# A change to a kernel

A Trainium2 kernel in Tile. Each change is traced through the code before it is run; then its result is given, and at the end why.

## The inputs

From the reference program:

~~~python
D_MODEL = 2048
BATCH = 1
SEQ = 256
DEPTH = 1
N_BRANCH = 4
BRANCH_WIDTH = D_MODEL // 4
LRU_WIDTH = BRANCH_WIDTH
LRU_BLOCKS = 8
LRU_BLOCK_DIM = LRU_WIDTH // LRU_BLOCKS
LRU_CONV = 4
LRU_C = 8.0
POOL_WIDTH = BRANCH_WIDTH
POOL_WINDOWS = (2, 4, 8, 16)
POOL_GROUPS = 4
POOL_GROUP_DIM = POOL_WIDTH // POOL_GROUPS
SCONV_WIDTH = BRANCH_WIDTH
SCONV_K = 3
ATTN_HEADS = 8
HEAD_DIM = BRANCH_WIDTH // ATTN_HEADS
ATTN_WIDTH = ATTN_HEADS * HEAD_DIM
Q_BLOCK = 128
D_FF = 4 * D_MODEL
EPS = 1e-6
IN_SIZES = (LRU_WIDTH, POOL_WIDTH, 3 * SCONV_WIDTH, 3 * ATTN_WIDTH, ATTN_HEADS, N_BRANCH * D_MODEL)
N_IN = sum(IN_SIZES)
HEAD_DIM_2 = 64
A_HEADS = 8
A_WIDTH = A_HEADS * HEAD_DIM_2
DILATED_PAIRS = ((128, 1), (512, 4), (2048, 16))
B_WIDTH = 512
CONV_WIDTH = 31
C_Q_HEADS = 16
C_KV_HEADS = 2
C_WIDTH = C_Q_HEADS * HEAD_DIM_2
C_WINDOW = 128
MIX_WIDTH = A_WIDTH + B_WIDTH + C_WIDTH
IN_WIDTH = sum(IN_WIDTHS)
D_FF_2 = -(-(8 * D_MODEL) // (3 * 256)) * 256
BLOCK = 128
def setup_inputs(seed=0):
    out = dict(first_inputs(seed))
    for name, value in second_inputs(seed + 1).items():
        if name != "x":
            out[name + "_2"] = value
    return out
def setup_inputs(seed=0):
    import zlib
    import numpy as np
    out = dict(_drawn_inputs(seed))
    spreads = {}
    factors = {'lru_br': 8.0,
     'lru_bi': 8.0,
     'q_norm_g': 4.522,
     'k_norm_g': 4.631,
     'norm1_g_2': 8.0,
     'a_q_g_2': 8.0,
     'a_k_g_2': 8.0,
     'conv_b_2': 26.001,
     'conv_ln_g_2': 45.395,
     'conv_ln_b_2': 43.936,
     'c_q_g_2': 8.0,
     'c_k_g_2': 8.0,
     'c_sinks_2': 129.716,
     'norm2_g_2': 6.291}
    for name, (base, spread) in spreads.items():
        noise = np.random.default_rng([zlib.crc32(name.encode()), seed]).standard_normal(out[name].shape)
        drawn = base * np.exp(spread * noise) if base else spread * noise
        out[name] = __import__('jax').numpy.asarray(drawn.astype(out[name].dtype))
    for name, factor in factors.items():
        out[name] = (out[name] * factor).astype(out[name].dtype)
    return out
~~~

## The kernel

This version passes the check below.

~~~python
from contextlib import ExitStack
import numpy as np
import concourse.bass as bass
import concourse.tile as tile
from concourse import mybir
from concourse._compat import with_exitstack
F32 = mybir.dt.float32
F32R = mybir.dt.float32r
I32 = mybir.dt.int32
AF = mybir.ActivationFunctionType
ALU = mybir.AluOpType
AX = mybir.AxisListType
D = 2048
S = 256
FF1 = 8192
FF2 = 5632
BIG = 1.0e30
AHEAD = 120
RATE1 = 1.6
RATE2 = 1.0
RATE3 = 1.9
EPS = 1e-6
WINDOWS = (2, 4, 8, 16)
PACK = [
    ("g_mix", 16), ("g_mlp", 16), ("g_n1", 16), ("g_n2", 16),
    ("lru_cw", 16), ("lru_cb", 4), ("lru_br", 4), ("lru_bi", 4), ("lru_lam", 4),
    ("pool_scale", 4), ("sconv_w", 12), ("forget_b", 1),
    ("q_g", 1), ("k_g", 1), ("aq_g", 1), ("ak_g", 1), ("cq_g", 1), ("ck_g", 1),
    ("conv_w", 124), ("conv_b", 4), ("ln_g", 4), ("ln_b", 4), ("sinks", 16),
]
CONST = [
    ("ident", 128), ("m0", 128), ("m1", 256), ("ma0", 128), ("ma1", 256), ("mc1", 256),
    ("strip", 32), ("onehot", 8), ("gm", 6), ("cnt", 64),
]
def _offsets(spec):
    out, o = {}, 0
    for n, w in spec:
        out[n] = (o, w)
        o += w
    return out, o
PACK_AT, PACK_W = _offsets(PACK)
CONST_AT, CONST_W = _offsets(CONST)
class Side:
    def __init__(self, rate):
        self.rate, self.credit, self.q = rate, 0.0, []
    def add(self, g):
        self.q.append(g)
        return g
    def step(self, g):
        c = next(g, None)
        if c is None:
            self.q.remove(g)
        return c
    def turn(self):
        self.credit = min(self.credit + self.rate, 2 * self.rate)
        for g in list(self.q):
            if self.credit <= 0:
                break
            self.credit -= self.step(g) or 0.0
    def finish(self, *gens):
        while any(g in self.q for g in gens or list(self.q)):
            for g in list(gens or self.q):
                if g in self.q:
                    self.step(g)
@with_exitstack
def two_blocks(ctx: ExitStack, tc: tile.TileContext, a: dict, out: bass.AP):
    nc = tc.nc
    act, dve, pe, pool = nc.scalar, nc.vector, nc.tensor, nc.gpsimd
    const = ctx.enter_context(tc.tile_pool(name="const", bufs=1))
    big = ctx.enter_context(tc.tile_pool(name="big", bufs=3))
    rawp = ctx.enter_context(tc.tile_pool(name="rawp", bufs=4))
    hip = ctx.enter_context(tc.tile_pool(name="hip", bufs=3))
    lop = ctx.enter_context(tc.tile_pool(name="lop", bufs=3))
    t1 = ctx.enter_context(tc.tile_pool(name="t1", bufs=4))
    tiny = ctx.enter_context(tc.tile_pool(name="tiny", bufs=4))
    mmp = ctx.enter_context(tc.tile_pool(name="mmp", bufs=2, space=bass.MemoryType.PSUM))
    auxp = ctx.enter_context(tc.tile_pool(name="auxp", bufs=2, space=bass.MemoryType.PSUM))
    res = const.tile([128, 16, S], F32, name="res")
    pack = const.tile([128, PACK_W], F32, name="pack")
    con = const.tile([128, CONST_W], F32, name="con")
    ones = const.tile([128, 128], F32, name="ones")
    rb = const.tile([128, S], F32, name="rb")
    sqacc = const.tile([128, S], F32, name="sqacc")
    rc = const.tile([128, 2, 1], F32, name="rc")
    r2 = const.tile([128, 2, 1], F32, name="r2")
    def P(name, i=0, n=None):
        o, w = PACK_AT[name]
        return pack[:, o + i:o + i + (n or 1)]
    def C(name, i=0, n=None):
        o, w = CONST_AT[name]
        return con[:, o + i:o + i + (w if n is None else n)]
    ident = C("ident")
    side = Side(RATE1)
    def aux(shape, name):
        return auxp.tile(shape, F32, tag="aux", name=name)
    def tmp(name="tm"):
        return t1.tile([128, S], F32, tag="tm", name=name)
    def th_tile(name="th"):
        return t1.tile([128, S], F32, tag="th", name=name, bufs=6)
    def load(src, shape, ahead=AHEAD):
        raw = rawp.tile(shape, F32, tag="raw", name="raw")
        hi = hip.tile(shape, F32R, tag="hi", name="hi")
        lo = lop.tile(shape, F32R, tag="lo", name="lo")
        with tc.high_priority(offset=ahead):
            nc.sync.dma_start(out=raw, in_=src)
            act.activation(hi, raw, AF.Copy)
            dve.tensor_sub(lo, raw, hi)
        return hi, lo
    def k_tile(ps, hi, lo, x, first, last, wide):
        if wide:
            if last:
                pe.matmul(ps[:, :S], lo, x[:, :S], start=False, stop=False)
            pe.matmul(ps, hi, x, start=first, stop=last)
            if not last:
                pe.matmul(ps[:, :S], lo, x[:, :S], start=False, stop=False)
        else:
            pe.matmul(ps[:, :S], hi, x[:, :S], start=first, stop=False)
            pe.matmul(ps[:, :S], hi, x[:, S:], start=False, stop=False)
            pe.matmul(ps[:, :S], lo, x[:, :S], start=False, stop=last)
    def group(w, xs, wide, k0=0, ks=None, ps=None, part=(True, True), pre=None, cut=8):
        ks = list(range(16)) if ks is None else ks
        if ps is None:
            ps = mmp.tile([128, 512], F32, tag="mm", name="ps")
        for h in range(0, len(ks), cut):
            kk = ks[h:h + cut]
            n = len(kk)
            hi, lo = pre[h // cut] if pre else load(w[:, k0 + kk[0]:k0 + kk[0] + n], [128, n, 128])
            for i, k in enumerate(kk):
                k_tile(ps, hi[:, i], lo[:, i], xs[:, k], part[0] and h + i == 0, part[1] and h + i == len(ks) - 1, wide)
            side.turn()
        return ps
    def scaled(ps, r, out_ap, wide):
        if wide:
            s = tmp("s")
            act.activation(s, ps[:, S:], AF.Copy)
            dve.tensor_add(s, ps[:, :S], s)
            dve.tensor_mul(out_ap, s, r)
        else:
            dve.tensor_mul(out_ap, ps[:, :S], r)
    def split(dst, k, src):
        act.activation(dst[:, k, :S], src, AF.Copy)
        dve.tensor_sub(dst[:, k, S:], src, dst[:, k, :S])
    def split_scaled(dst, k, src, g, on_act=True):
        if on_act:
            act.activation(dst[:, k, :S], src, AF.Identity, scale=g)
        else:
            dve.tensor_scalar(dst[:, k, :S], src, g, None, op0=ALU.mult)
        dve.scalar_tensor_tensor(dst[:, k, S:], src, g, dst[:, k, :S], op0=ALU.mult, op1=ALU.subtract)
    def rsqrt(v, tile_):
        sh = tile_(I32)
        dve.tensor_scalar(sh, v.bitcast(I32), 1, None, op0=ALU.logical_shift_right)
        y0 = tile_(I32)
        dve.tensor_scalar(y0, sh, -1, 0x5F3759DF, op0=ALU.mult, op1=ALU.add)
        y = y0.bitcast(F32)
        for i in range(3):
            u = tile_(F32)
            dve.tensor_mul(u, y, y)
            dve.scalar_tensor_tensor(u, u, -0.5, v, op0=ALU.mult, op1=ALU.mult)
            z = tile_(F32)
            dve.scalar_tensor_tensor(z, u, 1.5, y, op0=ALU.add, op1=ALU.mult)
            y = z
        return y
    def log1p_exp_neg_abs(z, tile_, got):
        m, e, q = tile_(F32), tile_(F32), tile_(F32)
        dve.scalar_tensor_tensor(m, z, -1.0, z, op0=ALU.mult, op1=ALU.max)
        act.activation(e, m, AF.Exp, scale=-1.0)
        yield 0.35
        dve.tensor_scalar(m, e, 2.0, None, op0=ALU.add)
        dve.reciprocal(m, m)
        yield 2.3
        dve.tensor_mul(e, e, m)
        dve.tensor_mul(q, e, e)
        dve.tensor_scalar(m, q, 1.0 / 19, None, op0=ALU.mult)
        yield 1.0
        for c in (17, 15, 13, 11, 9, 7, 5, 3):
            dve.scalar_tensor_tensor(m, m, 1.0 / c, q, op0=ALU.add, op1=ALU.mult)
            if c % 4 == 3:
                yield 0.7
        dve.scalar_tensor_tensor(m, m, 1.0, e, op0=ALU.add, op1=ALU.mult)
        dve.tensor_scalar(m, m, 2.0, None, op0=ALU.mult)
        got.append(m)
        yield 0.6
    def tiny_rsqrt(v, n):
        return rsqrt(v, lambda dt: tiny.tile([128, 2, n], dt, tag="crs", name="crs", bufs=8))
    def columns(ps, tiles, rhs):
        n = rhs.shape[-1]
        for i, t in enumerate(tiles):
            for h in range(2):
                pe.matmul(ps[:, h, n * i:n * i + n], t[:, 128 * h:128 * h + 128], rhs, start=True, stop=True)
    def inv_rms(sq, width):
        ps = aux([128, 2, 1], "cps")
        columns(ps, [sq], ones[:, 0:1])
        v = tiny.tile([128, 2, 1], F32, tag="cv", name="v")
        dve.tensor_scalar(v, ps, 1.0 / width, EPS, op0=ALU.mult, op1=ALU.add)
        return tiny_rsqrt(v, 1)
    def head_rms(ps, n):
        v = tiny.tile([128, 2, n], F32, tag="hv", name="hv")
        for h in range(2):
            dve.tensor_scalar(v[:, h], ps[:, h], r2[:, h], EPS, op0=ALU.mult, op1=ALU.add)
        y = tiny_rsqrt(v, n)
        o = tiny.tile([128, 2, n], F32, tag="ho", name="ho")
        for h in range(2):
            dve.tensor_scalar(o[:, h], y[:, h], rc[:, h], None, op0=ALU.mult)
        return o
    def spread(c, name):
        pb = aux([128, S], name)
        for h in range(2):
            pe.matmul(pb[:, 128 * h:128 * h + 128], c[:, h].to_broadcast([128, 128]), ident, start=True, stop=True)
        return pb
    def norm():
        y = inv_rms(sqacc, D)
        dve.tensor_copy(rc, y)
        act.activation(rb, spread(y, "pb"), AF.Copy)
        dve.tensor_mul(r2, y, y)
    def square_in(r, first):
        if first:
            act.activation(sqacc, r, AF.Square)
        else:
            q = tmp("q")
            act.activation(q, r, AF.Square)
            dve.tensor_add(sqacc, sqacc, q)
    def residual(j, ps, scale, wide, g, dst, first):
        r = res[:, j]
        dve.scalar_tensor_tensor(r, ps[:, :S], scale, r, op0=ALU.mult, op1=ALU.add)
        if wide:
            dve.scalar_tensor_tensor(r, ps[:, S:], scale, r, op0=ALU.mult, op1=ALU.add)
        if g is not None:
            split_scaled(dst, j, r, g)
            square_in(r, first)
    def head_rows(tiles, pool_, got, there=None):
        n = len(tiles)
        while there is not None and len(there) < n - 2:
            yield 0.0
        ps = aux([2 * n, S], "hps")
        for j, t in enumerate(tiles):
            while there is not None and len(there) <= j:
                yield 0.0
            sq = tmp("sq")
            act.activation(sq, t, AF.Square)
            pe.matmul(ps, C("strip", 16 - 2 * j, 2 * n), sq, start=j == 0, stop=j == n - 1)
            if j % 2:
                yield 0.1
        rows = pool_.tile([2 * n, S], F32, tag=f"hrow{n}", name="hrow")
        act.activation(rows, ps, AF.Copy)
        yield 0.1
        ct = aux([128, 2, 2 * n], "ct")
        for h in range(2):
            pe.transpose(ct[:, h], rows[:, 128 * h:128 * h + 128], ident[0:2 * n, 0:2 * n])
        y = head_rms(ct, 2 * n)
        yield 1.4
        rt = aux([2 * n, S], "rt")
        for h in range(2):
            pe.transpose(rt[:, 128 * h:128 * h + 128], y[:, h], ident)
        act.activation(rows, rt, AF.Copy)
        got.append(rows)
        yield 0.1
    def head_scale(rows, j, pool_):
        ps = aux([128, S], "hsc")
        n = rows.shape[0]
        es = pool_.tile([n, 2, 64], F32, tag="es", name="es", bufs=2)
        pool.tensor_copy(es, ident[0:n, 2 * j:2 * j + 2].unsqueeze(2).to_broadcast([n, 2, 64]))
        pe.matmul(ps, es, rows, start=True, stop=True)
        return ps
    def scale_qk(qt, kt, g, rows, nq, pool_):
        for j in range(nq):
            dve.tensor_mul(qt[j], qt[j], head_scale(rows, j, pool_))
            dve.scalar_tensor_tensor(kt[j], kt[j], g, head_scale(rows, nq + j, pool_), op0=ALU.mult, op1=ALU.mult)
            yield 0.7
    def attn_head(att, h, qt, kt, v, m0, m1, dst, kd, ready, pair, scale=None, init=None, cum=None, sinks=None, pts=None, v_ok=True):
        while not ready():
            yield 0.0
        sc = scale() if scale is not None else None
        cm = cum() if cum is not None else None
        lg = auxp.tile([128, 512], F32, tag="lg", name="lg", bufs=4)
        sl = slice(64 * h, 64 * h + 64)
        seg = (slice(0, 128), slice(128, 384))
        for b in (1, 0):
            n = 128 * b + 128
            pe.matmul(lg[:, seg[b]], qt[sl, 128 * b:128 * b + 128], kt[sl, 0:n], start=True, stop=cm is None)
            if cm is not None:
                pe.matmul(lg[:, seg[b]], cm[0][:, 128 * b:128 * b + 128], cm[1][:, 0:n], start=False, stop=True)
        yield 0.2 if cm is not None else 0.0
        sp = att.tile([128, 384], F32, tag="sp", name="sp", bufs=4)
        mn = tiny.tile([128, 2], F32, tag="mn", name="mn", bufs=6)
        sm = tiny.tile([128, 2], F32, tag="sm", name="sm", bufs=6)
        for b in (1, 0):
            dve.tensor_tensor_reduce(
                sp[:, seg[b]], lg[:, seg[b]], (m0, m1)[b], 1.0 if sc is None else sc[:, b],
                3.0e38 if init is None else init, op0=ALU.add, op1=ALU.min, accum_out=mn[:, b:b + 1])
            act.activation(sp[:, seg[b]], sp[:, seg[b]], AF.Exp, bias=mn[:, b:b + 1], scale=-1.0, accum_out=sm[:, b:b + 1])
        yield 0.85
        if sinks is not None:
            dd = tiny.tile([128, 2], F32, tag="dd", name="dd")
            act.activation(dd, mn, AF.Exp, bias=sinks)
            dve.tensor_add(sm, sm, dd)
        rs = tiny.tile([128, 2], F32, tag="rcp", name="rcp", bufs=6)
        dve.reciprocal(rs, sm)
        for b in range(2):
            dve.tensor_scalar(sp[:, seg[b]], sp[:, seg[b]], rs[:, b:b + 1], None, op0=ALU.mult)
        yield 0.5
        if not pair:
            pair.append(att.tile([128, 2, 384], F32, tag="pts", name="pts", bufs=1 if cum is not None else 2) if pts is None else pts)
        pt = pair[0]
        for i in range(3):
            pe.transpose(lg[:, 128 * i:128 * i + 128], sp[:, 128 * i:128 * i + 128], ident)
        act.activation(pt[:, h], lg[:, 0:384], AF.Copy)
        pair.append(h)
        yield 0.0
        if h:
            while not v_ok or len(pair) < 3:
                yield 0.0
            o = lg[:, 0:S]
            for c0, p0, kb, st, en in ((0, 0, 0, True, True), (128, 128, 0, True, False), (128, 256, 1, False, True)):
                for i in range(2):
                    pe.matmul(o[64 * i:64 * i + 64, c0:c0 + 128], v(i, kb), pt[:, i, p0:p0 + 128], start=st, stop=en)
            split(dst, kd, o)
            yield 0.4
    def moving(w, xs, n):
        ps = [mmp.tile([128, 512], F32, tag="mm", name=f"mv{h}") for h in range(2)]
        for i in range(8):
            hi, lo = load(w[i], [128, 2, n])
            for k in range(2):
                kk = 2 * i + k
                for h in range(2):
                    xh = xs[:, kk, 128 * h:128 * h + 128]
                    xl = xs[:, kk, S + 128 * h:S + 128 * h + 128]
                    pe.matmul(ps[h][:, :n], xh, hi[:, k], start=kk == 0, stop=False)
                    pe.matmul(ps[h][:, :n], xh, lo[:, k], start=False, stop=False)
                    pe.matmul(ps[h][:, :n], xl, hi[:, k], start=False, stop=kk == 15)
            side.turn()
        return ps
    act.dma_start(out=pack, in_=a["pack"])
    wf = []
    for i in range(8):
        nc.sync.dma_start(out=res[:, 2 * i:2 * i + 2], in_=a["xT"][:, 2 * i:2 * i + 2])
        if i % 2 == 0:
            wf.append(load(a["w_f"][0][:, 2 * i:2 * i + 4], [128, 4, 128], 0))
    pool.memset(ones, 1.0)
    xs = big.tile([128, 16, 512], F32R, tag="big", name="xs")
    for k in range(16):
        split_scaled(xs, k, res[:, k], P("g_mix", k), on_act=k % 2 == 1)
    ph = ExitStack()
    ph1 = ph.enter_context(tc.tile_pool(name="ph1", bufs=1))
    def p1(name, dt=F32):
        return ph1.tile([128, S], dt, tag=name, name=name)
    ab = big.tile([128, 18, S], F32, tag="big", name="ab")
    q_t = [ab[:, j] for j in range(4)]
    k_t = [ab[:, 4 + j] for j in range(4)]
    v_t = ab[:, 8:12].rearrange("p (h c) t -> p h (c t)", h=2)
    wri = ab[:, 12:16].rearrange("p a (b c) -> p (a b) c", b=2)
    wpl = ab[:, 16:18].rearrange("p a (b c) -> p (a b) c", b=2)
    ps_f = group(a["w_f"][0], xs, False, pre=wf, cut=4)
    for i in range(8):
        sq2 = ph1.tile([128, 2, S], F32, tag="thr", name="sq2", bufs=2)
        act.activation(sq2, res[:, 2 * i:2 * i + 2], AF.Square)
        if i == 0:
            dve.tensor_add(sqacc, sq2[:, 0], sq2[:, 1])
        else:
            dve.tensor_add(sqacc, sqacc, sq2[:, 0])
            dve.tensor_add(sqacc, sqacc, sq2[:, 1])
    nc.sync.dma_start(out=con, in_=a["con"])
    ps_q = group(a["w_in"][20], xs, False)
    norm()
    cums = []
    def forget_gen():
        z = p1("u")
        scaled(ps_f, rb, z, False)
        dve.tensor_scalar(z, z, P("forget_b"), None, op0=ALU.add)
        yield 0.6
        l1 = []
        yield from log1p_exp_neg_abs(z, lambda dt: ph1.tile([128, S], dt, tag="rs", name="lf", bufs=4), l1)
        dve.scalar_tensor_tensor(z, z, 0.0, l1[0], op0=ALU.min, op1=ALU.subtract)
        yield 0.35
        cum = p1("tt")
        dve.tensor_tensor_scan(cum, ones[:, 0:1].to_broadcast([128, S]), z, 0.0, op0=ALU.mult, op1=ALU.add)
        chi = p1("av", F32R)
        act.activation(chi, cum, AF.Copy)
        dve.tensor_sub(cum, cum, chi)
        yield 0.9
        cl, cr = p1("cl", F32R), p1("cr")
        dve.tensor_scalar(z, chi, C("gm", 0, 1), C("gm", 2, 1), op0=ALU.mult, op1=ALU.add)
        dve.scalar_tensor_tensor(cl, cum, C("gm", 1, 1), z, op0=ALU.mult, op1=ALU.add)
        dve.tensor_scalar(z, chi, C("gm", 3, 1), C("gm", 5, 1), op0=ALU.mult, op1=ALU.add)
        dve.scalar_tensor_tensor(cr, cum, C("gm", 4, 1), z, op0=ALU.mult, op1=ALU.add)
        cums.extend((cl, cr))
        yield 1.1
    gqk = tiny.tile([128, 1], F32, tag="gqk", name="gqk")
    dve.scalar_tensor_tensor(gqk, P("q_g"), -0.125, P("k_g"), op0=ALU.mult, op1=ALU.mult)
    ready, v_ok = [], []
    def qk_gen(pool_, there, ready):
        rows = []
        yield from head_rows(q_t + k_t, pool_, rows, there)
        for c in scale_qk(q_t, k_t, gqk, rows[0], 4, pool_):
            ready.append(1)
            yield c
    there = []
    side.add(forget_gen())
    side.add(qk_gen(ph1, there, ready))
    act.activation(q_t[0], ps_q[:, :S], AF.Copy)
    there.append(0)
    for j in range(1, 8):
        act.activation(q_t[j] if j < 4 else k_t[j - 4], group(a["w_in"][20 + j], xs, False)[:, :S], AF.Copy)
        there.append(j)
    ys = big.tile([128, 16, 512], F32R, tag="big", name="ys")
    def head1(j, h, pair):
        def cum():
            crh = ph1.tile([128, S], F32R, tag="crh", name="crh", bufs=4)
            dve.tensor_scalar(crh, cums[1], C("onehot", 2 * j + h, 1), None, op0=ALU.mult)
            return cums[0], crh
        return attn_head(ph1, h, q_t[j], k_t[j], lambda i, kb: v_t[:, kb, 128 * j + 64 * i:128 * j + 64 * i + 64],
                         C("m0"), C("m1"), ys, 12 + j, lambda: len(ready) > j and cums, pair, cum=cum, v_ok=v_ok)
    for j in range(4):
        pair = []
        for h in range(2):
            side.add(head1(j, h, pair))
    mv = moving(a["w_v"], xs, 512)
    for h in range(2):
        act.activation(v_t[:, h], mv[h], AF.Identity, scale=rc[:, h])
    v_ok.append(1)
    nc.sync.dma_start(out=wri, in_=a["lru_w"])
    nc.sync.dma_start(out=wpl, in_=a["pool_w"])
    sp4 = tiny.tile([128, 4], F32, tag="sp4", name="sp4")
    l4 = []
    for _ in log1p_exp_neg_abs(P("lru_lam", 0, 4), lambda dt: tiny.tile([128, 4], dt, tag="l4", name="l4"), l4):
        pass
    dve.tensor_scalar(sp4, P("lru_lam", 0, 4), -1.0, 0.0, op0=ALU.mult, op1=ALU.max)
    dve.tensor_add(sp4, sp4, l4[0])
    dve.tensor_scalar(sp4, sp4, 4.0, None, op0=ALU.mult)
    sp4n = tiny.tile([128, 4], F32, tag="sp4n", name="sp4n")
    dve.tensor_scalar(sp4n, sp4, -1.0, None, op0=ALU.mult)
    hbr = tiny.tile([128, 8], F32, tag="hbr", name="hbr")
    dve.tensor_scalar(hbr, P("lru_br", 0, 8), 0.5, None, op0=ALU.mult)
    def lru_gen(j, xa):
        u = p1("u")
        act.activation(u, xa[:, 0:S], AF.Identity, scale=P("lru_cw", j), bias=P("lru_cb", j))
        for k in range(1, 4):
            dve.scalar_tensor_tensor(u, xa[:, k:k + S], P("lru_cw", 4 * k + j), u, op0=ALU.mult, op1=ALU.add)
        yield 1.05
        pr = aux([128, 2, S], "pr")
        thr = ph1.tile([128, 2, S], F32, tag="thr", name="thr", bufs=2)
        for i in range(2):
            pe.matmul(pr[:, i], wri[:, 4 * i + j], u, start=True, stop=True)
            act.activation(thr[:, i], pr[:, i], AF.Tanh, scale=0.5, bias=hbr[:, 4 * i + j:4 * i + j + 1])
        tt = p1("tt")
        act.activation(tt, thr[:, 0], AF.Tanh, scale=sp4[:, j:j + 1], bias=sp4[:, j:j + 1])
        av = p1("av")
        act.activation(av, thr[:, 0], AF.Exp, scale=sp4n[:, j:j + 1], bias=sp4n[:, j:j + 1])
        yield 0.05
        dve.scalar_tensor_tensor(u, thr[:, 1], 1.0, u, op0=ALU.add, op1=ALU.mult)
        dve.scalar_tensor_tensor(u, u, 0.5 ** 0.5, tt, op0=ALU.mult, op1=ALU.mult)
        dve.scalar_tensor_tensor(tt, tt, 1.0, tt, op0=ALU.add, op1=ALU.mult)
        yield 1.05
        y = rsqrt(tt, lambda dt: ph1.tile([128, S], dt, tag="rs", name="rs", bufs=4))
        yield 3.4
        dve.tensor_mul(u, u, y)
        dve.tensor_tensor_scan(tt, av, u, 0.0, op0=ALU.mult, op1=ALU.add)
        split(ys, j, tt)
        yield 1.2
    def pool_gen(j, xp):
        win = WINDOWS[j]
        cur, sh = xp, 1
        while sh < win:
            nx = ph1.tile([128, S + 16], F32, tag="pad2", name="nx", bufs=2)
            if 2 * sh < win:
                pool.memset(nx[:, 0:16], 0.0)
            o = 16 if 2 * sh >= win else sh
            dve.tensor_add(nx[:, o:], cur[:, o:], cur[:, o - sh:S + 16 - sh])
            cur, sh = nx, 2 * sh
        yield 0.35 * (j + 1)
        pl = p1("u")
        dve.scalar_tensor_tensor(pl[:, 16:], cur[:, 32:], 1.0 / win, xp[:, 32:], op0=ALU.mult, op1=ALU.subtract)
        dve.tensor_mul(pl[:, :16], cur[:, 16:32], C("cnt", 16 * j, 16))
        dve.tensor_sub(pl[:, :16], pl[:, :16], xp[:, 16:32])
        yield 0.5
        pp = aux([128, S], "pp")
        pe.matmul(pp, wpl[:, j], pl, start=True, stop=True)
        split_scaled(ys, 4 + j, pp, P("pool_scale", j))
        yield 0.35
    def sconv_gen(j, zc, gb):
        cv = p1("u")
        act.activation(cv, zc[:, 0:S], AF.Identity, scale=P("sconv_w", j))
        for k in range(1, 3):
            dve.scalar_tensor_tensor(cv, zc[:, k:k + S], P("sconv_w", 4 * k + j), cv, op0=ALU.mult, op1=ALU.add)
        dve.tensor_mul(cv, cv, gb)
        yield 1.05
        split(ys, 8 + j, cv)
        yield 0.35
    seq = []
    def in_turn(n):
        for i in range(n):
            while len(seq) <= i:
                yield 0.0
            yield from seq[i]
    side.add(in_turn(12))
    for j in range(4):
        xa = ph1.tile([128, S + 3], F32, tag="pad", name="xa", bufs=3)
        pool.memset(xa[:, 0:3], 0.0)
        scaled(group(a["w_in"][j], xs, False), rb, xa[:, 3:], False)
        seq.append(lru_gen(j, xa))
    for j in range(4):
        zc = ph1.tile([128, S + 2], F32, tag="pad", name="zc", bufs=3)
        pool.memset(zc[:, 0:2], 0.0)
        gc = th_tile("gc")
        scaled(group(a["w_in"][12 + j], xs, False), rb, gc, False)
        xc = th_tile("xc")
        scaled(group(a["w_in"][16 + j], xs, False), rb, xc, False)
        dve.tensor_mul(zc[:, 2:], gc, xc)
        gb = th_tile("gb")
        scaled(group(a["w_in"][8 + j], xs, False), rb, gb, False)
        seq.append(sconv_gen(j, zc, gb))
    for j in range(4):
        xp = ph1.tile([128, S + 16], F32, tag="pad", name="xp", bufs=3)
        pool.memset(xp[:, 0:16], 0.0)
        scaled(group(a["w_in"][4 + j], xs, False), rb, xp[:, 16:], False)
        seq.append(pool_gen(j, xp))
    mg = None
    for j in range(16):
        ths = []
        for n in (3, 0, 2, 1):
            g = th_tile()
            scaled(group(a["w_g"][16 * n + j], xs, True), rb, g, True)
            act.activation(g, g, AF.Tanh, scale=0.5)
            ths.append(g)
        if j == 0:
            side.finish()
            ph.close()
            mg = big.tile([128, 16, 512], F32R, tag="big", name="mg")
        for hb in range(2):
            hi, lo = load(a["w_b"][j][:, 8 * hb:8 * hb + 8], [128, 8, 128])
            for i in range(2):
                n = (3, 0, 2, 1)[2 * hb + i]
                pb = auxp.tile([128, S], F32, tag="lg", name="pbr", bufs=4)
                for k in range(4):
                    k_tile(pb, hi[:, 4 * i + k], lo[:, 4 * i + k], ys[:, 4 * n + k], k == 0, k == 3, False)
                g = ths[2 * hb + i]
                dve.scalar_tensor_tensor(g, g, 1.0, pb, op0=ALU.add, op1=ALU.mult)
                if hb or i:
                    dve.tensor_add(ths[0], ths[0], g)
        split(mg, j, ths[0])
    xs = big.tile([128, 16, 512], F32R, tag="big", name="xs1")
    for j in range(16):
        residual(j, group(a["w_out"][j], mg, True), 0.5, True, P("g_mlp", j), xs, j == 0)
    norm()
    def up1(c):
        t = big.tile([128, 16, 512], F32R, tag="big", name="a1")
        for i in range(16):
            u = tmp("uu")
            scaled(group(a["w_up"][16 * c + i], xs, True), rb, u, True)
            dve.scalar_tensor_tensor(u, u, 0.0, u, op0=ALU.max, op1=ALU.mult)
            split(t, i, u)
        return t
    def down1(c, t):
        last = c == 3
        nx = big.tile([128, 16, 512], F32R, tag="big", name="xs2") if last else None
        for j in range(16):
            residual(j, group(a["w_down"][j], t, True, k0=16 * c), 1.0, True, P("g_n1", j) if last else None, nx, j == 0)
        return nx
    ts = {0: up1(0), 1: up1(1)}
    down1(0, ts[0])
    ts[2] = up1(2)
    down1(1, ts[1])
    ts[3] = up1(3)
    down1(2, ts[2])
    xs = down1(3, ts[3])
    norm()
    W2 = a["w_in2"]
    mix = big.tile([128, 16, 512], F32R, tag="big", name="mix")
    ph = ExitStack()
    ph2 = ph.enter_context(tc.tile_pool(name="ph2", bufs=1))
    cwh = ph2.tile([128, 124], F32, name="cwh")
    dve.tensor_scalar(cwh, P("conv_w", 0, 124), 0.5, None, op0=ALU.mult)
    lnh = ph2.tile([128, 8], F32, name="lnh")
    dve.tensor_scalar(lnh, P("ln_g", 0, 8), 0.5, None, op0=ALU.mult)
    onesw = ph2.tile([128, 128], F32, name="onesw")
    pool.memset(onesw, 1.0 / 512)
    nsk = ph2.tile([128, 16], F32, name="nsk")
    dve.tensor_scalar(nsk, P("sinks", 0, 16), -1.0, None, op0=ALU.mult)
    yb = ph2.tile([128, 4, S], F32, name="yb")
    ab = big.tile([128, 31, S], F32, tag="big", name="ab2")
    q_t = [ab[:, j] for j in range(4)]
    k_t = [ab[:, 4 + j] for j in range(4)]
    v_t = ab[:, 8:12].rearrange("p (h c) t -> p h (c t)", h=2)
    cq_t, ckp = ab[:, 12:20], ab[:, 20:22]
    ptx = ph2.tile([128, 3, S], F32, name="ptx")
    pt_t = [x.rearrange("p a t -> p (a t)").rearrange("p (h x) -> p h x", h=2)
            for x in (ab[:, 22:25], ab[:, 25:28], ab[:, 28:31], ptx)]
    side.rate = RATE2
    hps = []
    def conv_gen(j):
        while len(hps) <= j:
            yield 0.0
        hp = hps[j]
        y = yb[:, j]
        act.activation(y, hp[:, 0:S], AF.Identity, scale=cwh[:, j:j + 1], bias=P("conv_b", j))
        for k in range(1, 31):
            dve.scalar_tensor_tensor(y, hp[:, k:k + S], cwh[:, 4 * k + j:4 * k + j + 1], y, op0=ALU.mult, op1=ALU.add)
            if k % 2 == 0:
                yield 0.7
    def ln_gen():
        for j in range(4):
            yield from conv_gen(j)
        mu = aux([128, S], "mu")
        for j in range(4):
            pe.matmul(mu, onesw, yb[:, j], start=j == 0, stop=j == 3)
        yield 0.05
        va = ph2.tile([128, S], F32, name="va")
        for j in range(4):
            dve.tensor_sub(yb[:, j], yb[:, j], mu)
            if j == 0:
                act.activation(va, yb[:, j], AF.Square)
            else:
                q = tmp("vq")
                act.activation(q, yb[:, j], AF.Square)
                dve.tensor_add(va, va, q)
            yield 0.7
        lc = inv_rms(va, 512)
        yield 1.0
        lb = spread(lc, "lb")
        act.activation(va, lb, AF.Copy)
        yield 0.05
        for j in range(4):
            y = yb[:, j]
            dve.tensor_mul(y, y, va)
            act.activation(y, y, AF.Identity, scale=lnh[:, j:j + 1], bias=lnh[:, 4 + j:5 + j])
            th = ph2.tile([128, S], F32, tag="lth", name="lth")
            act.activation(th, y, AF.Tanh)
            dve.scalar_tensor_tensor(y, th, 1.0, y, op0=ALU.add, op1=ALU.mult)
            split(mix, 4 + j, y)
            yield 1.05
    for j in range(4):
        hp = ph2.tile([128, S + 30], F32, tag="hp", name="hp", bufs=4)
        pool.memset(hp[:, 0:30], 0.0)
        th = th_tile("thc")
        scaled(group(W2[16 + j], xs, False), rb, th, False)
        act.activation(th, th, AF.Tanh, scale=0.5)
        bu = th_tile("bu")
        scaled(group(W2[12 + j], xs, False), rb, bu, False)
        dve.scalar_tensor_tensor(hp[:, 30:], th, 1.0, bu, op0=ALU.add, op1=ALU.mult)
        hps.append(hp)
        if j == 0:
            g_conv = side.add(ln_gen())
    gqk = tiny.tile([128, 1], F32, tag="gqk", name="gqk2")
    dve.scalar_tensor_tensor(gqk, P("aq_g"), -0.125, P("ak_g"), op0=ALU.mult, op1=ALU.mult)
    ready, v_ok = [], []
    def head_a(j, h, pair):
        return attn_head(ph2, h, q_t[j], k_t[j], lambda i, kb: v_t[:, kb, 128 * j + 64 * i:128 * j + 64 * i + 64],
                         C("ma0"), C("ma1"), mix, j, lambda: len(ready) > j, pair, pts=pt_t[j], v_ok=v_ok)
    there = []
    side.add(qk_gen(ph2, there, ready))
    for j in range(4):
        pair = []
        for h in range(2):
            side.add(head_a(j, h, pair))
    for j in range(8):
        act.activation(q_t[j] if j < 4 else k_t[j - 4], group(W2[j], xs, False)[:, :S], AF.Copy)
        there.append(j)
    side.rate = RATE3
    ckr = ph2.tile([128, S], F32, name="ckr")
    act.activation(ckr, group(W2[28], xs, False)[:, :S], AF.Copy)
    gck = tiny.tile([128, 1], F32, tag="gck", name="gck")
    dve.scalar_tensor_tensor(gck, P("cq_g"), -0.125, P("ck_g"), op0=ALU.mult, op1=ALU.mult)
    ck_ok, cq_ok, cq_sc = [], [], []
    def ck_gen():
        rows = []
        yield from head_rows([ckr], ph2, rows)
        hs = head_scale(rows[0], 0, ph2)
        dve.scalar_tensor_tensor(ckr, ckr, gck, hs, op0=ALU.mult, op1=ALU.mult)
        for g in range(2):
            for h in range(2):
                pool.dma_start(out=ckp[64 * h:64 * h + 64, g], in_=ckr[64 * g:64 * g + 64])
        ck_ok.append(1)
        yield 0.4
    side.add(ck_gen())
    cvr = th_tile("cvr")
    scaled(group(W2[29], xs, False), rb, cvr, False)
    cvt = ph2.tile([128, 2, 128], F32, name="cvt")
    ptv = aux([128, 2, 128], "ptv")
    for h in range(2):
        pe.transpose(ptv[:, h], cvr[:, 128 * h:128 * h + 128], ident)
    act.activation(cvt, ptv, AF.Copy)
    def cq_gen(j):
        while len(cq_ok) < j + 2:
            yield 0.0
        sqs = []
        for i in range(2):
            sq = tmp("sqc")
            act.activation(sq, cq_t[:, j + i], AF.Square)
            sqs.append(sq)
        yield 0.0
        ps = aux([128, 2, 4], "cqs")
        columns(ps, sqs, C("strip", 16, 2))
        o = ph2.tile([128, 2, 4], F32, tag="cqo", name="cqo", bufs=2)
        dve.tensor_copy(o, head_rms(ps, 4))
        cq_sc.append(o)
        yield 1.3
    def head_c(j, h, pair):
        g = j // 4
        i = 2 * (j % 2) + h
        n = 2 * j + h
        return attn_head(ph2, h, cq_t[:, j], ckp[:, g], lambda _, kb: cvt[:, kb, 64 * g:64 * g + 64],
                         C("m0"), C("mc1"), mix, 8 + j, lambda: ck_ok and len(cq_sc) > j // 2, pair,
                         scale=lambda: cq_sc[j // 2][:, :, i:i + 1], init=nsk[:, n:n + 1], sinks=P("sinks", n, 1))
    g_c = []
    for j in range(0, 8, 2):
        g_c.append(side.add(cq_gen(j)))
        for i in (j, j + 1):
            pair = []
            g_c += [side.add(head_c(i, h, pair)) for h in range(2)]
    for j in range(8):
        act.activation(cq_t[:, j], group(W2[20 + j], xs, False)[:, :S], AF.Copy)
        cq_ok.append(j)
    mv = moving(a["w_av"], xs, 512)
    for h in range(2):
        act.activation(v_t[:, h], mv[h], AF.Identity, scale=rc[:, h])
    v_ok.append(1)
    side.finish(*g_c)
    pso = [group(a["w_out2"][j], mix, False, ks=list(range(8, 16)), part=(True, False)) for j in range(2)]
    side.finish(g_conv)
    for j in range(2):
        group(a["w_out2"][j], mix, False, ks=list(range(4, 8)), ps=pso[j], part=(False, False))
    side.finish()
    ph.close()
    xs = big.tile([128, 16, 512], F32R, tag="big", name="xs3")
    for j in range(2):
        group(a["w_out2"][j], mix, False, ks=list(range(0, 4)), ps=pso[j], part=(False, True))
        residual(j, pso[j], 1.0, False, P("g_n2", j), xs, j == 0)
    for j in range(2, 16):
        residual(j, group(a["w_out2"][j], mix, True), 1.0, True, P("g_n2", j), xs, False)
    norm()
    CH = (16, 16, 12)
    OFF = (0, 16, 32)
    def up2(c):
        t = big.tile([128, 16, 512], F32R, tag="big", name="a2")
        for i in range(CH[c]):
            jj = OFF[c] + i
            g = th_tile("gg")
            scaled(group(a["w_gate2"][jj], xs, True), rb, g, True)
            th = th_tile("th2")
            act.activation(th, g, AF.Tanh, scale=0.5)
            dve.scalar_tensor_tensor(g, th, 1.0, g, op0=ALU.add, op1=ALU.mult)
            u = th_tile("u2")
            scaled(group(a["w_up2"][jj], xs, True), rb, u, True)
            dve.tensor_mul(u, u, g)
            split(t, i, u)
        return t
    def down2(c, t):
        for j in range(16):
            residual(j, group(a["w_down2"][j], t, True, k0=OFF[c], ks=list(range(CH[c]))), 0.5, True, None, None, False)
            if c == 2:
                nc.sync.dma_start(out=out[j], in_=res[:, j])
    d0 = up2(0)
    d1 = up2(1)
    down2(0, d0)
    d2 = up2(2)
    down2(1, d1)
    down2(2, d2)
def _tiles(w):
    k, n = w.shape
    return np.ascontiguousarray(w.reshape(k // 128, 128, n // 128, 128).transpose(2, 1, 0, 3))
def _moving(w):
    k, n = w.shape
    return np.ascontiguousarray(w.reshape(8, 2, 128, n).transpose(0, 2, 1, 3))
def _cols(v):
    v = np.asarray(v)
    return v.reshape(-1, v.shape[-1] // 128, 128).transpose(2, 0, 1).reshape(128, -1)
def _constants():
    q = np.arange(128)[:, None]
    k = np.arange(128)[None, :]
    c = np.zeros((128, CONST_W), np.float32)
    def put(name, v):
        o, w = CONST_AT[name]
        c[:, o:o + w] = v
    put("ident", np.eye(128))
    caus = np.where(k <= q, 0.0, BIG)
    put("m0", caus)
    put("m1", np.concatenate([np.zeros((128, 128)), caus], 1))
    def dil(d):
        n = ((d >= 0) & (d <= 128)).astype(int) + ((d >= 0) & (d % 4 == 0) & (d <= 512)) + ((d >= 0) & (d % 16 == 0) & (d <= 2048))
        return np.where(n > 0, -np.log(np.maximum(n, 1)), BIG)
    put("ma0", dil(q - k))
    put("ma1", np.concatenate([dil(q + 128 - k), dil(q - k)], 1))
    put("mc1", np.concatenate([np.where(q + 128 - k <= 127, 0.0, BIG), caus], 1))
    strip = np.zeros((128, 32))
    strip[:64, 16] = 1.0 / 64
    strip[64:, 17] = 1.0 / 64
    put("strip", strip)
    p = np.arange(128)
    put("onehot", (p[:, None] % 32) == np.arange(8)[None, :])
    g = [(p // 32 == i) & (p % 32 < 8) for i in range(4)]
    put("gm", np.stack([-1.0 * g[0], -1.0 * g[1], g[2] | g[3], g[2], g[3], g[0] | g[1]], 1).astype(np.float32))
    t = np.arange(16)
    put("cnt", np.tile(np.concatenate([1.0 / np.minimum(t + 1, w) for w in WINDOWS])[None], (128, 1)))
    return c
def _arrays(i):
    f = {k: np.asarray(v) for k, v in i.items()}
    w = f["w_in"][0]
    o = {}
    o["xT"] = np.ascontiguousarray(f["x"][0].T.reshape(16, 128, S).transpose(1, 0, 2))
    o["w_in"] = _tiles(w[:, :3584])
    wf = np.zeros((D, 128), np.float32)
    for g in range(4):
        wf[:, 32 * g:32 * g + 8] = w[:, 4096:4104]
    o["w_f"] = _tiles(wf)
    o["w_v"] = _moving(w[:, 3584:4096])
    o["w_g"] = _tiles(w[:, 4104:])
    o["w_b"] = _tiles(f["w_branch"][0][[3, 0, 2, 1]].reshape(D, D))
    o["w_out"] = _tiles(f["w_out"][0])
    o["w_up"] = _tiles(f["w_mlp_up"][0])
    o["w_down"] = _tiles(f["w_mlp_down"][0])
    w2 = f["w_in_2"][0]
    o["w_in2"] = _tiles(w2)
    o["w_av"] = _moving(w2[:, 1024:1536])
    o["w_out2"] = _tiles(f["w_out_2"][0])
    o["w_gate2"] = _tiles(f["w_gate_2"][0])
    o["w_up2"] = _tiles(f["w_up_2"][0])
    o["w_down2"] = _tiles(f["w_down_2"][0])
    blk = np.zeros((128, 8, 128), np.float32)
    for i_, nm in enumerate(("lru_wr", "lru_wi")):
        for j in range(4):
            for h in range(2):
                blk[64 * h:64 * h + 64, 4 * i_ + j, 64 * h:64 * h + 64] = f[nm][0, 2 * j + h]
    o["lru_w"] = blk
    o["pool_w"] = np.ascontiguousarray(f["pool_w"][0].transpose(1, 0, 2))
    pk = np.zeros((128, PACK_W), np.float32)
    def put(name, v):
        s, n = PACK_AT[name]
        pk[:, s:s + n] = v
    put("g_mix", _cols(f["norm_mix_g"][0]))
    put("g_mlp", _cols(f["norm_mlp_g"][0]))
    put("g_n1", _cols(f["norm1_g_2"][0]))
    put("g_n2", _cols(f["norm2_g_2"][0]))
    put("lru_cw", _cols(f["lru_conv_w"][0]))
    put("lru_cb", _cols(f["lru_conv_b"][0]))
    put("lru_br", _cols(f["lru_br"][0]))
    put("lru_bi", _cols(f["lru_bi"][0]))
    put("lru_lam", _cols(f["lru_lambda"][0]))
    put("pool_scale", _cols(f["pool_scale"][0]))
    put("sconv_w", _cols(f["sconv_w"][0]))
    fb = np.zeros((128, 1), np.float32)
    for g in range(4):
        fb[32 * g:32 * g + 8, 0] = f["forget_b"][0]
    put("forget_b", fb)
    for n, s in (("q_g", "q_norm_g"), ("k_g", "k_norm_g"), ("aq_g", "a_q_g_2"), ("ak_g", "a_k_g_2"), ("cq_g", "c_q_g_2"), ("ck_g", "c_k_g_2")):
        put(n, np.concatenate([f[s][0], f[s][0]])[:, None])
    put("conv_w", _cols(f["conv_w_2"][0]))
    put("conv_b", _cols(f["conv_b_2"][0]))
    put("ln_g", _cols(f["conv_ln_g_2"][0]))
    put("ln_b", _cols(f["conv_ln_b_2"][0]))
    put("sinks", np.broadcast_to(f["c_sinks_2"][0][None], (128, 16)))
    o["pack"] = pk
    o["con"] = _constants()
    return o
def kernel(**inputs):
    import concourse.bacc as _bacc
    import concourse.tile as _tile
    from concourse.bass_utils import run_bass_kernel_spmd as _run
    nc = _bacc.Bacc("TRN2", target_bir_lowering=False, num_devices=1)
    arrays, args = {}, {}
    for name, v in _arrays(inputs).items():
        arrays[f"in_{name}_dram"] = v
        args[name] = nc.dram_tensor(f"in_{name}_dram", v.shape, F32, kind="ExternalInput").ap()
    out = nc.dram_tensor("out_0_dram", (16, 128, S), F32, kind="ExternalOutput").ap()
    with _tile.TileContext(nc) as tc:
        two_blocks(tc, args, out)
    r = _run(nc, [arrays], core_ids=[0])
    got = np.asarray(r.results[0]["out_0_dram"]).reshape(D, S).T
    return np.ascontiguousarray(got)[None]
~~~

## The check

Each version is built for the chip and then run in the instruction-level simulator with its race detector on. The run must end, and the outputs must be finite and agree with the reference within bounds. A version can fail by a data race, a semaphore race, a deadlock, NaN or inf, wrong values, a read of memory that it has not written, or a refusal by the build. The simulator fills memory that was never written with NaN and refuses most reads of bytes that still belong to an earlier tile. Tile gives a tile its slot at its first write; tiles of one tag take their slots in the order in which the code first writes them, while other ready work may be reordered; a deadlock over slots is found when the kernel is built.

## Change 1, to the kernel above

~~~diff
--- before.py
+++ after.py
@@ -175,7 +175,7 @@
         for c in (17, 15, 13, 11, 9, 7, 5, 3):
             dve.scalar_tensor_tensor(m, m, 1.0 / c, q, op0=ALU.add, op1=ALU.mult)
             if c % 4 == 3:
-                yield 0.7
+                yield 0.7 if 0 else 0.0
         dve.scalar_tensor_tensor(m, m, 1.0, e, op0=ALU.add, op1=ALU.mult)
         dve.tensor_scalar(m, m, 2.0, None, op0=ALU.mult)
         got.append(m)
@@ -309,7 +309,7 @@
         if h:
             while not v_ok or len(pair) < 3:
                 yield 0.0
-            o = lg[:, 0:S]
+            o = (lg if v_ok is True else auxp.tile([128, 512], F32, tag="lg", name="lgo", bufs=4))[:, 0:S]
             for c0, p0, kb, st, en in ((0, 0, 0, True, True), (128, 128, 0, True, False), (128, 256, 1, False, True)):
                 for i in range(2):
                     pe.matmul(o[64 * i:64 * i + 64, c0:c0 + 128], v(i, kb), pt[:, i, p0:p0 + 128], start=st, stop=en)
@@ -593,9 +593,9 @@
         y = yb[:, j]
         act.activation(y, hp[:, 0:S], AF.Identity, scale=cwh[:, j:j + 1], bias=P("conv_b", j))
         for k in range(1, 31):
-            dve.scalar_tensor_tensor(y, hp[:, k:k + S], cwh[:, 4 * k + j:4 * k + j + 1], y, op0=ALU.mult, op1=ALU.add)
+            pool.scalar_tensor_tensor(y, hp[:, k:k + S], cwh[:, 4 * k + j:4 * k + j + 1], y, op0=ALU.mult, op1=ALU.add)
             if k % 2 == 0:
-                yield 0.7
+                yield 0.7 if 0 else 0.0
     def ln_gen():
         for j in range(4):
             yield from conv_gen(j)
@@ -745,7 +745,7 @@
         return t
     def down2(c, t):
         for j in range(16):
-            residual(j, group(a["w_down2"][j], t, True, k0=OFF[c], ks=list(range(CH[c]))), 0.5, True, None, None, False)
+            residual(j, group(a["w_down2"][j], t, (c, j) != (2, 15), k0=OFF[c], ks=list(range(CH[c]))), 0.5, (c, j) != (2, 15), None, None, False)
             if c == 2:
                 nc.sync.dma_start(out=out[j], in_=res[:, j])
     d0 = up2(0)
~~~

### Trace

1. The diff, hunk by hunk.
   - `log1p_exp_neg_abs`: four yields cost 0.0 instead of 0.7; only the `side` credit changes.
   - `attn_head`: `o` becomes a fresh tile `lgo` of PSUM tag "lg" (4 slots) unless `v_ok is True`.
   - `conv_gen`: the 30 taps move from VectorE to GpSimd, and their yields cost 0.0.
   - `down2`: for (c, j) = (2, 15), `group` and `residual` take `wide=False`.

2. Log hunk. The yields stay, so `forget_gen` still has 12 yields and fills `cums` at its 12th step. The groups for j=1..7 give 14 turns, and credit never blocks this first generator. `cums` exists before any head runs; only pacing moves.

3. Which heads get `lgo`? Phases 1 and 2 pass a list, `[]` then `[1]`, and a list is never `True`. Both therefore allocate; `head_c` keeps the default `True` and its own `lg`. The shape is the same 2 KiB bank, giving 2 mm + 2 aux + 4 lg = 8 banks.

4. Could phase 1 deadlock? `pts` has `bufs=1` there. Pair 1's copy into `pts` waits for pair 0's output matmuls, which now need a new lg slot. Four lg tiles of later pairs ahead of `lgo` would close a cycle, so the order has to be run.
   - `there` reaches 8 before `moving`, whose 8 turns are M1..M8. `qk_gen` spends 0.1, 0.1, 1.4, 0.1, then 0.7 in each of M5..M8.
   - M5: heads (0,0) and (0,1) take lg.
   - M6, credit 3.2: 0.7, 0.85 and 0.85 are spent, then (1,0) and (1,1) take lg; 0.4 remains.
   - M7, credit 2.0: ends at -0.55 inside (1,0). M8, credit 1.05: pair 0 transposes and copies; ends at -0.15.
   - First turn after `v_ok`, credit 1.45: (0,1) takes `lgo`. Only pair 1's two tiles can be held, so a slot is available.

5. Pair 1's `lgo` is the closer case. That same turn then spends 0.4, 0, 0.85 and 0.2 for (2,0), reaching about zero, so rounding decides whether (2,1) also starts.
   - If it stops: the next turn issues (2,1) and (3,0), ending at -0.15. The following turn ends at -0.75. The next, at 0.85, reaches (1,1) first and issues `lgo` before (3,1). Three tiles are held and the fourth slot takes it.
   - If it continues: the next turns end at -0.8 and -0.2, and `lgo` comes with only pair 2's tiles held.
   
   Pair 2's `lgo` has only pair 3's two tiles ahead. No cycle forms in either branch.

6. Phase 2 heads use `pts=pt_t[j]`, four separate regions, so their first lg tiles release after the copy without waiting for `v_t`. Interleaved `head_c` pairs use two `pts` slots and finish in their own lg, so progress of earlier pairs never needs a later `lgo`. `v_t` comes from `moving`, which uses tag mm. This closes for the changed pacing too.

7. Is `lgo` fully written? The matmuls cover columns 0:128 and 128:256 on partitions 0:64 and 64:128. In columns 128:256 both starts precede the accumulating matmuls, with no start in those quadrants between. The Trainium skill's PSUM page says a first matmul clears bits but keeps data, so columns 0:128 survive. `split` reads exactly `[:, 0:S]`.

8. GpSimd taps: `y`, `hp` and `cwh` are SBUF fp32, and no PSUM operand appears, the one memory the skill denies that engine. Input, output and scalar start at partition 0. Each tap reads its predecessor's `y` on the same partitions, while the ScalarE first tap and VectorE readers of `yb` are ordered by Tile's dependencies. The skill does not name this instruction for GpSimd; that is a residual build risk, not a shown fault.

9. Zero-cost conv yields still advance `ln_gen` once a turn. `side.finish(g_conv)` precedes reads of mix rows 4..7, and the full `side.finish()` precedes rows 0..3 and `ph.close()`. The matmuls into the aux tile `mu` read only `onesw` and `yb`, so it likely adds no cycle.

10. Last projection: 12 k-tiles split 8 + 4. Narrow `k_tile` issues hi·xh, hi·xl and lo·xh into `ps[:, :S]`, start on the first and stop on the last. `residual` with `wide=False` adds only that half, so the same three products reach `res[:, 15]` once.

11. Forecast: a pass. The riskiest new access is pair 1's `lgo`, closed by (1,1) preceding (3,1) in `for g in list(self.q)`; the remaining doubt is the build accepting the tap on GpSimd.

Verdict before the run: it passes the check (chance of passing: 75 in 100).

### Result

The version was refused by the build.

~~~text
ValueError: I-14817: Engine Pool is invalid for TensorScalarPtr instruction. Must be DVE. A scalar_tensor_tensor runs only on the Vector engine (DVE), and the compiler refuses the program. Use nc.vector.scalar_tensor_tensor
  line 59, in turn: self.credit -= self.step(g) or 0.0
  line 50, in step: c = next(g, None)
  line 601, in ln_gen: yield from conv_gen(j)
  line 596, in conv_gen: pool.scalar_tensor_tensor(y, hp[:, k:k + S], cwh[:, 4 * k + j:4 * k + j + 1], y, op0=ALU.mult, op1=ALU.add)
~~~

## Trying a fix

The message refuses a TensorScalarPtr instruction on Engine Pool: a `scalar_tensor_tensor` must be on DVE. The frames go from `turn` (line 59) and `step` (line 50) through `ln_gen` (line 601) to the tap in `conv_gen` (line 596). The first step that finds `hps[0]` issues the ScalarE tap, then k = 1 raises the error. The change's `dve` to `pool` on that line set it off. Step 8 named only a build risk and expected acceptance. The repair can issue all 30 taps per j on VectorE. Splitting each tap into a GpSimd multiply and add would need a scratch tile and 60 instructions per j, so restoring the engine is smaller. No other printed line issues `pool.scalar_tensor_tensor`. The zero-cost yields, `lgo` and the narrow last projection stay.

~~~diff
--- before.py
+++ after.py
@@ -594,5 +594,5 @@
         act.activation(y, hp[:, 0:S], AF.Identity, scale=cwh[:, j:j + 1], bias=P("conv_b", j))
         for k in range(1, 31):
-            pool.scalar_tensor_tensor(y, hp[:, k:k + S], cwh[:, 4 * k + j:4 * k + j + 1], y, op0=ALU.mult, op1=ALU.add)
+            dve.scalar_tensor_tensor(y, hp[:, k:k + S], cwh[:, 4 * k + j:4 * k + j + 1], y, op0=ALU.mult, op1=ALU.add)
             if k % 2 == 0:
                 yield 0.7 if 0 else 0.0
~~~

The tap is again the instruction that the passing kernel builds, with the same operands and no new tile. The refusal stopped the build inside phase 2, so a slot deadlock over `lgo` could still be hidden. A recount puts at most three other lg tiles ahead of pair 1's `lgo`, and the phase 2 `pts` regions are separate. The zero-cost yields only move issue order, and the narrow projection keeps its three products. A pass is likely. Chance of passing: 89 in 100.

The patched version passed the check.

The run confirms that the build accepts the taps on VectorE and that the whole program passes; it was not run on a chip. The patch cures the fault and gives up the move of the taps to GpSimd. A GpSimd multiply into a scratch tile and an add in `conv_gen` is the other way to mend it, untried; the message refuses TensorScalarPtr on Pool, and no run shows that the build takes a multiply by the per-partition scalar from `cwh` there. The zero-cost yields, `lgo` and the narrow last projection passed together, so no run proves any of them alone.

## Why change 1 failed

The rule that decides the case comes from the build: `scalar_tensor_tensor` exists on the Vector engine alone. SBUF operands and sound dependencies cannot make up for an operation that the engine lacks. Before the change these lines were protected because every call of it in the kernel, the taps included, was on `dve`.

On a chip. The build refuses this version, so no program exists and nothing reaches a chip.

The trace in hindsight. Step 8 went wrong. It wrote "no PSUM operand appears, the one memory the skill denies that engine" and checked operand memory, partitions and dependencies, then filed the instruction itself as "a residual build risk, not a shown fault". Whether GpSimd has this operation at all was the question. The printed code gives a warning sign: `pool` is used only for `memset`, `tensor_copy` and `dma_start`.

Step 11 then called the `lgo` slot order the riskiest access, although the new engine for an instruction was the larger risk and comes earlier in the build than the schedule.

The recount of steps 2 and 4 holds: 12 yields, 14 turns, and the credits for M5 to M8. The first build stopped before slots were placed. The patched version keeps `lgo`, the yields and the narrow projection and passes, which agrees with the conclusions of steps 4 to 7, 9 and 10; it does not show which branch of step 5 the credits took.

To carry over. When a change moves an instruction from `nc.vector` to `nc.gpsimd`, check that the target engine has that very operation before checking memories and dependencies; here `scalar_tensor_tensor` is refused outside the Vector engine.
